# A change to a kernel

A Trainium2 kernel in raw Bass. Each change is traced through the code before it is run; then its result is given, and at the end why.

## The inputs

From the reference program:

~~~python
D_MODEL = 1024
BATCH = 1
SEQ = 256
DEPTH = 2
N_HEADS_A = 8
HEAD_DIM_A = 64
D_A = N_HEADS_A * HEAD_DIM_A
ATTN_PATTERNS = ((128, 1), (512, 4), (2048, 16))
ATTN_BLOCK = 128
NUM_BUCKETS = 32
MAX_DISTANCE = 2048
N_HEADS_M = 4
HEAD_DIM_M = 128
D_M = N_HEADS_M * HEAD_DIM_M
CONV_K = 4
MLSTM_CHUNK = 128
P_IN = 3 * D_A + 2 * D_M
D_FF = 2816
N_EXPERTS = 8
TOP_K = 2
D_FF_E = 3584
N_DENSE = (DEPTH + 1) // 2
N_MOE = DEPTH // 2
ALPHA = (2.0 * DEPTH) ** 0.25
BETA = (8.0 * DEPTH) ** -0.25
LN_EPS = 1e-5
CONV_CH = D_MODEL // 4
CONV_WIDTH = 31
MOBA_HEADS = 4
MOBA_HEAD_DIM = D_MODEL // 16
MOBA_WIDTH = MOBA_HEADS * MOBA_HEAD_DIM
MOBA_BLOCK = 256
MOBA_TOPK = 3
MOBA_Q_CHUNK = 64
GLA_HEADS = 4
GLA_WIDTH = D_MODEL // 2
GLA_DV = GLA_WIDTH // GLA_HEADS
GLA_DK = GLA_DV // 2
GLA_GATE_RANK = 16
GLA_TAU = 16.0
GLA_CHUNK = 32
MIX_WIDTH = CONV_CH + MOBA_WIDTH + GLA_WIDTH
FFN_CONV_WIDTH = 3
NORM_EPS = 1e-6
NEG_INF = -1e30
COL_A = 2 * CONV_CH
COL_B = 3 * MOBA_WIDTH
def setup_inputs(seed=0):
    out = dict(first_inputs(seed))
    for name, value in second_inputs(seed + 1).items():
        if name != "x":
            out[name + "_2"] = value
    return out
def setup_inputs(seed=0):
    import zlib
    import numpy as np
    out = dict(_drawn_inputs(seed))
    spreads = {}
    factors = {'b_gate': 8.0,
     'conv_b': 2.947,
     'm_norm_g': 6.485,
     'router_b': 7.921,
     'conv_b_2': 2.705,
     'conv_ln_b_2': 6.216,
     'gla_gate_b_2': 2.734,
     'ffn_conv_b_2': 3.057}
    for name, (base, spread) in spreads.items():
        noise = np.random.default_rng([zlib.crc32(name.encode()), seed]).standard_normal(out[name].shape)
        drawn = base * np.exp(spread * noise) if base else spread * noise
        out[name] = __import__('jax').numpy.asarray(drawn.astype(out[name].dtype))
    for name, factor in factors.items():
        out[name] = (out[name] * factor).astype(out[name].dtype)
    return out
~~~

## The kernel

This version passes the check below. Parts that the changes do not touch are left out, as marked.

~~~python
from contextlib import ExitStack
import numpy as np
import concourse.bass as bass
from concourse import mybir
ALU = mybir.AluOpType
ACT = mybir.ActivationFunctionType
F32 = mybir.dt.float32
F32R = mybir.dt.float32r
BF16 = mybir.dt.bfloat16
I32 = mybir.dt.int32
AX_X = mybir.AxisListType.X
P = 128
TT = 2
S = TT * P
D = 1024
KC = D // P
# ... lines 17 to 21 left out
HA, HDA = 8, 64
DA = HA * HDA
HM, HDM = 4, 128
DM = HM * HDM
# ... lines 26 to 31 left out
HB, HDB = 4, 64
# ... lines 33 to 38 left out
AHEAD = 2
# ... lines 40 to 44 left out
MOE_STEPS = D_FF_E // FFC
# ... lines 46 to 53 left out
SCATTER_STEP, PUT_STEP, DISPATCH_STEP = 2, 7, 9
QUARTERS = ((0, 0), (0, 1), (1, 0), (1, 1))
QUARTER_BANKS = (0, 1, 3, 0)
# ... lines 57 to 64 stand in the diff
NUM_BANK = (2, 6)
FROW = 32
ROWS1 = 40
CONV_B_COL, GATE_B_COL, GAIN_M_COL = 16, 20, 36
WO_UNITS = ((0, 256), (256, 256), (512, 256), (768, 128), (896, 128))
assert 10 + len(MERGE_UNITS) + len(WO_UNITS) == MIX1_UNITS
# ... lines 71 to 79 left out
def constants():
# ... lines 81 to 108 left out
    assert all(a.shape[1] == sum(g.values()) for a, g in zip(packed, GROUPS))
    return packed, onehot
class Count:
    def __init__(self, const, terms=()):
        self.const, self.terms = const, tuple(terms)
# ... lines 114 to 126 left out
    def turns(self, ring):
        assert all(k % ring == 0 for _, k in self.terms)
# ... lines 129 to 142 left out
def build(nc, A, out):
    ctx = ExitStack()
    with ctx:
        def sb(name, shape, dt=F32, scope=None):
            return (scope or ctx).enter_context(nc.sbuf_tensor(name, shape, dt))
        S_ = Signals(nc, ctx)
        bias_rows = nc.dram_tensor("bias_rows", (HA * BUCKET_W,), F32, kind="Internal").ap()
# ... lines 150 to 155 left out
        yA_hi = sb("yA_hi", [P, 4, S], F32R)
        yA_lo = sb("yA_lo", [P, 4, S], F32R)
        with ExitStack() as shared:
            wqk = sb("wqk", [P, 12, HDM], scope=shared)
# ... lines 160 to 162 left out
        stat = sb("stat", [P, 192])
        norm_gb = sb("norm_gb", [P, 2, D])
        K = {}
        def const_tile(name, group, scope=None):
            t = sb(name, [P, sum(group.values())], scope=scope)
# ... lines 168 to 174 left out
        with ExitStack() as b1:
            cst1 = const_tile("cst1", CONST1, b1)
            bias = sb("bias", [P, HA, S], scope=b1)
# ... lines 178 to 180 left out
            with ExitStack() as m1:
# ... lines 182 to 187 left out
                with ExitStack() as s:
                    wt0 = sb("wt0", [P, HM, S], scope=s)
                    wt1 = sb("wt1", [P, HM, P], scope=s)
                xmT = sb("xmT", [P, HM, CONV_K - 1 + S], scope=m1)
                xcT = sb("xcT", [P, HM, S], scope=m1)
                with ExitStack() as s:
                    pT1 = sb("pT1", [P, 2, 3, P], scope=s)
                    ht = sb("ht", [P, TT, HM, HDM], scope=s)
                qT = sb("qT", [P, HM, S], scope=m1)
                kT = sb("kT", [P, HM, S], scope=m1)
                with ExitStack() as s:
                    ga = sb("ga", [P, KC, S], scope=s)
                with ExitStack() as s:
                    bvec = sb("bvec", [HA, BUCKET_W], scope=s)
                    onehot_sb = sb("onehot_sb", [BUCKETS, BUCKET_W], scope=s)
                    relrow = sb("relrow", [BUCKETS, HA], scope=s)
                qmT = sb("qmT", [P, HM, S], scope=m1)
                kmT = sb("kmT", [P, HM, S], scope=m1)
                with ExitStack() as s:
                    gm = sb("gm", [P, KC, S], scope=s)
# ... lines 208 to 210 left out
                sc0 = sb("sc0", [P, HA, P], scope=m1)
                sc1 = sb("sc1", [P, HA, S], scope=m1)
                with ExitStack() as s:
                    vT = sb("vT_place", [P, HM, S], scope=s)
                zg = sb("zg", [P, TT, DM], scope=m1)
                vA = sb("vA", [P, TT, DM], scope=m1)
# ... lines 217 to 241 left out
        with ExitStack() as b2:
# ... lines 243 to 250 left out
            with ExitStack() as m2:
# ... lines 252 to 265 left out
                with ExitStack() as s:
                    qbT = sb("qbT", [P, 2, S], scope=s)
                    kbT = sb("kbT", [P, 2, S], scope=s)
                    vb = sb("vb", [P, TT, HB * HDB], scope=s)
                    sb0 = sb("sb0", [P, HB, P], scope=s)
                    sb1 = sb("sb1", [P, HB, S], scope=s)
                    pT2 = sb("pT2", [P, 2, 3, P], scope=s)
# ... lines 273 to 294 left out
        def bank(b, *shape):
            n = int(np.prod(shape))
            v = ps[:, b:b + -(-n // HALF), :].rearrange("p b n -> p (b n)")[:, 0:n]
            if len(shape) == 2:
                v = v.rearrange("p (a b) -> p a b", a=shape[0])
            if len(shape) == 3:
                v = v.rearrange("p (a b c) -> p a b c", a=shape[0], b=shape[1])
            return v
# ... lines 303 to 305 left out
        def _(sp):
            def load(u, src, width, passed=False):
# ... lines 308 to 311 left out
                dst = raw[:, slot, 0:width].rearrange("p (k n) -> p k n", k=src.shape[1])
                sp.dma_start(dst, src).then_inc(raw_landed[slot], 16)
# ... lines 314 to 343 left out
            def expert_step(item, e, before, j):
                _, at = moe_step(item, j)
# ... lines 346 to 364 left out
            with sp.Fori(0, 2) as L:
# ... lines 366 to 370 left out
                for m, (kind, c) in enumerate(MERGE_UNITS):
                    if kind in br:
                        load(u + (10 + m), columns(br[kind], HALF * c, HALF), UW)
                    else:
                        load(u + (10 + m), columns(w_gate, D * (kind == "gm") + 256 * c, 256), UW)
# ... lines 376 to 407 left out
        def _(pool):
# ... lines 409 to 414 left out
            pool.dma_start(bias_rows.rearrange("(h n) -> h n", h=HA), bvec[:]).then_inc(S_.bias_stored, 16)
            pool.wait_ge(S_.bias_stored, 16)
            pool.dma_start(shifted[:], bass.AP(tensor=bias_rows.tensor, offset=0, ap=[[1, P], [BUCKET_W, HA], [1, S]]))\
# ... lines 418 to 445 left out
            with pool.Fori(0, 2) as L:
# ... lines 447 to 452 left out
                p2 = lambda dst, src: pool.dma_start(dst, src).then_inc(S_.p2_loaded, 16)
# ... lines 454 to 463 left out
                p2(gain_b[:], over(A["moba_out_g_2"][L], HB * HDB))
# ... lines 465 to 469 left out
                def tap(k, dst):
                    for c in range(2):
                        pool.tensor_scalar(dst[:, c, :], avT[:, c, k:k + S], cols2[:, 2 * k + c:2 * k + c + 1], None, ALU.mult)
# ... lines 473 to 483 left out
        def _(pe):
            def unit_parts(u, k, n):
                pe.wait_ge(S_.lo_ready, u.value(plus=RAW + 1))
                slot = u.const % SPL
                return [w[:, slot, 0:k * n].rearrange("p (k n) -> p k n", k=k) for w in (w_hi, w_lo)]
            def product(out, lhs, rhs, first, last):
# ... lines 490 to 502 stand in the diff
                for t in range(TT):
                    for k, c in enumerate(chunks):
                        m = product(outs[t], [v[:, t * P:(t + 1) * P] for v in c], [v[:, k, :] for v in w],
# ... lines 506 to 508 left out
            yA_chunks = [(yA_hi[:, k, :], yA_lo[:, k, :]) for k in range(4)]
            yM_chunks = [(yM_hi[:, k, :], yM_lo[:, k, :]) for k in range(4)]
            def transpose_x(src, count):
                for b in range(4):
                    o = bank(4 + b, 2, TT, P)
                    for c in range(2):
                        for t in range(TT):
                            m = pe.transpose(o[:, c, t, :], src[:, t, (2 * b + c) * P:(2 * b + c + 1) * P], ident)
# ... lines 517 to 525 left out
            def feed_forward(u, steps, count, hh, hl, sig):
                def up(at, b):
                    project_T(at, b)
# ... lines 529 to 550 left out
                        down(at + 2, q, j + -1)
                for j in range(2 * pairs + 1, steps):
                    at = u + (2 + STEP * (j - 1))
# ... lines 554 to 561 stand in the diff
                    if h >= 2:
                        pe.wait_ge(s_ready, L * heads + (h - 1))
                    pe.transpose(o[:, 0, :], sc[0][:, h, :], ident)
                    pe.transpose(o[:, 1, :], sc[1][:, h, 0:P], ident)
                    pe.transpose(o[:, 2, :], sc[1][:, h, P:S], ident).then_inc(s_psum, 1)
                def values(h):
                    pe.wait_ge(s_ready, L * heads + (h + 1))
                    b, cols = pT[:, h % 2], slice(h * w, (h + 1) * w)
                    o0, o1 = [ps[:, b_, cols] for b_ in out_bank]
# ... lines 571 to 582 stand in the diff
                    for c in range(2):
                        for t in range(TT):
                            m = pe.transpose(o[:, c, t, :], src(t, 2 * b + c), ident)
                    m.then_inc(done, 1)
            def mixer1(L, u):
                def bank_free(g):
                    if g >= 2:
                        pe.wait_ge(S_.proj1_out, L * OUT1 + (g - 1))
                def T(n):
                    bank_free(n)
                    project_T(u + n, n % 2)
                def tok(n):
                    bank_free(n)
                    project_tok(u + n, [bank(n % 2, TT, 256)[:, t, :] for t in range(TT)], x_chunks, 256)
                def values():
                    pe.wait_ge(S_.p1_loaded, L * 96 + 96)
                    pe.sem_inc(S_.pe_passed, 1)
                    pe.wait_ge(S_.proj1_out, L * OUT1 + 2)
                    for h in range(HM):
                        pe.matmul(bank(2, HM, S)[:, h, :], wqk[:, 8 + h, :], xmT[:, h, CONV_K - 1:], start=True, stop=True)
                    for t in range(TT):
                        for h in range(HM):
                            at = CONV_K - 1 + t * P
                            m = pe.matmul(ps[:, 4 + t, h * P:(h + 1) * P], xmT[:, h, at:at + P], wqk[:, 8 + h, :],
                                          start=True, stop=True)
                    m.then_inc(S_.v_m_psum, 1)
                def relative_bias():
# ... lines 610 to 613 left out
                    for h in range(HA):
                        m = pe.matmul(bank(4, HA, S)[:, h, :], K["flip"], shifted[:, h, :], start=True, stop=True)
# ... lines 616 to 625 left out
                def gates():
                    pe.wait_ge(S_.qk_m_ready, L + 1)
                    for c in range(12):
                        m = pe.matmul(ps[0:FROW + 4, 6, 0:S], w_if[:, c, :], (qmT, kmT, vT)[c // 4][:, c % 4, :],
# ... lines 630 to 636 left out
                def early_scores():
                    pe.wait_ge(S_.proj1_out, L * OUT1 + 6)
                    for h in range(HA):
# ... lines 640 to 644 left out
                def late_scores():
                    pe.wait_ge(S_.scores1_in, L * 3 + 2)
# ... lines 647 to 653 left out
                def decay_columns():
# ... lines 655 to 661 left out
                    for h in range(HM):
                        m = pe.matmul(bank(6, HM, S)[:, h, :], ident[0:HM, h:h + 1].to_broadcast([HM, P]), rowu[:],
                                      start=True, stop=True)
# ... lines 665 to 678 stand in the diff
                            o = ps[:, NUM_BANK[t] + h // 2, (h % 2) * E1:(h % 2 + 1) * E1]
                            m = pe.matmul(o, wt0[:, h, t * P:(t + 1) * P], vme[:, 0, h, :], start=True, stop=t == 0)
                            if t:
                                m = pe.matmul(o, wt1[:, h, :], vme[:, 1, h, :], start=False, stop=True)
# ... lines 683 to 699 left out
                values()
# ... lines 701 to 709 left out
                tok(6)
                early_scores()
                input_rows()
                tok(7)
# ... lines 714 to 733 stand in the diff
                    if kind in ("ga", "gm"):
                        bank_free(g)
                        project_T(at, g % 2)
                        g += 1
                    else:
                        if (kind, c) == ("m", 0):
                            pe.wait_ge(S_.yT_lo_ready, L * 4 + 4)
                        if (kind, c) == ("m", 1):
                            pe.wait_ge(S_.gated_ready, L + 1)
                        branch(at, yA_chunks if kind == "a" else yM_chunks, BRANCH_BANK[kind, c])
                for n, (c0, w) in enumerate(WO_UNITS):
                    o = [ps[:, 2 * t + c0 // HALF, c0 % HALF:c0 % HALF + w] for t in range(TT)]
                    if n:
                        project_tok(u + (22 + n), o, x_chunks, w)
                        continue
# ... lines 749 to 872 left out
            def mixer2(L, u):
                pe.wait_ge(S_.xn_ready, L * 2 + 6)
                transpose_x(xn, L * 8 + 28)
                def bank_free(n):
                    if n >= 4:
                        pe.wait_ge(S_.proj2_out, L * 11 + (n - 3))
                def tok(n):
                    bank_free(n)
                    project_tok(u + n, [bank(n % 4, TT, 256)[:, t, :] for t in range(TT)], x_chunks, 256)
                def T(n):
                    bank_free(n)
                    project_T(u + n, n % 4)
# ... lines 885 to 898 left out
                tok(4)
# ... lines 900 to 905 left out
                for h in range(HB):
# ... lines 907 to 910 left out
                for h in range(HB):
# ... lines 912 to 918 left out
                T(6)
                tok(7)
                tok(8)
# ... lines 922 to 928 stand in the diff
                    for c in range(2):
                        m = pe.transpose(ps[:, 0, (2 * t + c) * P:(2 * t + c + 1) * P], kdT[:, c, t * P:(t + 1) * P], ident)
                m.then_inc(S_.kd_psum, 1)
# ... lines 932 to 938 left out
                pe.wait_ge(S_.pT2_ready, L * HB + HB)
# ... lines 940 to 995 left out
            pe.matmul(ps[0:HA, 0, 0:BUCKET_W], relrow[:], onehot_sb[:], start=True, stop=True).then_inc(S_.bvec_psum, 1)
# ... lines 997 to 1015 left out
        def _(act):
            def split(u, width=UW):
                act.wait_ge(raw_landed[u.const % RAW], u.turns(RAW).value(16, 16))
                act.wait_ge(S_.unit_used, u.value(plus=1))
                act.activation(w_hi[:, u.const % SPL, 0:width], raw[:, u.const % RAW, 0:width], ACT.Copy)\
                   .then_inc(S_.hi_ready, 1)
            def split_next(u):
                for n in range(AHEAD):
# ... lines 1024 to 1026 left out
            def x_parts(count):
                for b in range(4):
                    act.wait_ge(S_.xT_psum, count + b + 1)
                    act.activation(xT_hi[:, 2 * b:2 * b + 2, :], bank(4 + b, 2, S), ACT.Copy).then_inc(S_.xT_hi_ready, 1)
            def y_parts(first, dst, psum, count, done):
                for b in range(2):
                    act.wait_ge(psum, count + b + 1)
                    act.activation(dst[:, 2 * b:2 * b + 2, :], bank(first + b, 2, S), ACT.Copy).then_inc(done, 1)
# ... lines 1035 to 1037 left out
            def feed_forward(u, steps, count, hh, sig, gated):
                def step(j, at, odd, dyn, first):
# ... lines 1040 to 1044 left out
                    act.activation(hh[:, odd], sig["h"][:, odd].rearrange("p (c n) -> p c n", c=2), ACT.Copy)\
# ... lines 1046 to 1058 left out
            def conv2(at, odd, dyn, after):
                act.wait_ge(S_.h2_ready, dyn.value(plus=1))
                used(at)
                act.activation(u_a[:, odd, :, 2:], bank(4 + 2 * odd, 2, S), ACT.Copy).then_inc(S_.ua_ready, 1)
                split(after)
                used(at + 1)
                act.activation(u_g[:, odd, :, 2:], bank(5 + 2 * odd, 2, S), ACT.Copy).then_inc(S_.ug_ready, 1)
# ... lines 1066 to 1074 stand in the diff
                    out(n, xmT[:, 2 * n:2 * n + 2, CONV_K - 1:], bank(n, 2, S))
                act.wait_ge(S_.p1_cols_psum, L + 1)
                act.activation(cols1[:], ps[:, 7, 0:ROWS1], ACT.Copy).then_inc(S_.p1_cols_ready, 1)
# ... lines 1078 to 1080 left out
                act.activation(vT[:], bank(2, HM, S), ACT.Copy)
                for t in range(TT):
                    m = act.activation(vme[:, t, :, 0:HDM], bank(4 + t, HM, HDM), ACT.Copy)
# ... lines 1084 to 1087 left out
                for c in range(4):
                    m = act.activation(xcT[:, c, :], xcT[:, c, :], ACT.Silu, bias=cols1[:, CONV_B_COL + c:CONV_B_COL + c + 1])
# ... lines 1090 to 1094 left out
                act.activation(qmT[:], bank(2, HM, S), ACT.Copy)
                act.activation(kmT[:], bank(4, HM, S), ACT.Copy).then_inc(S_.qk_m_ready, 1)
# ... lines 1097 to 1099 left out
                act.activation(rowx[:], ps[0:FROW + 4, 6, 0:S], ACT.Identity, bias=b_if[:])
# ... lines 1101 to 1103 left out
                act.activation(rowe[:], rowe[:], ACT.Exp, scale=-1.0)
                act.drain()
                act.activation(rowe[:], rowe[:], ACT.Ln, bias=1.0).then_inc(S_.f_ln, 1)
                split(u + 9)
                out(6, vA[:, :, 0:256], bank(0, TT, 256))
                act.wait_ge(S_.smax1, L * 2 + 1)
                for h in range(HA):
                    m = act.activation(sc0[:, h, :], sc0[:, h, :], ACT.Exp, bias=stat[:, 160 + h:161 + h])
                m.then_inc(S_.expd1, 1)
                split(u + 10)
                out(7, vA[:, :, 256:512], bank(1, TT, 256))
# ... lines 1115 to 1124 stand in the diff
                    act.activation(wt0[:, h, P:S], bank(6, HM, S)[:, h, P:S], ACT.Exp, bias=stat[:, 16 + h:17 + h], scale=-1.0)
                for h in range(HM):
# ... lines 1127 to 1151 stand in the diff
                                               scale=cols1[:, GAIN_M_COL + c_:GAIN_M_COL + c_ + 1])
                            if c_ % 2:
                                m.then_inc(S_.yT_hi_ready, 1)
                    if kind in ("ga", "gm"):
                        used(u + (10 + m_))
                        v, b0 = (ga, GATE_B_COL) if kind == "ga" else (gm, GATE_B_COL + KC)
                        for i in range(2):
                            m = act.activation(v[:, 2 * c + i, :], bank(g % 2, 2, S)[:, i, :], ACT.Sigmoid,
# ... lines 1160 to 1165 stand in the diff
                for n, (c0, w) in enumerate(WO_UNITS):
                    k = n + AHEAD
                    split(u + (22 + k), KC * WO_UNITS[k][1] if k < len(WO_UNITS) else UW)
                layer_norm_root(L * 3 + 2)
                x_parts(L * 8 + 4)
            def layer_norm_root(count):
                square_root(S_.sqrt_in, S_.sqrt_out, count, stat[:, 120:122])
            def router():
                act.wait_ge(S_.rexp_in, 1)
                act.activation(rt[:, 0], rt[:, 0], ACT.Exp).then_inc(S_.rexp_out, 1)
            def experts(extra):
                def tokens(item):
                    act.wait_ge(S_.xg_psum, item.value(plus=1))
                    for b in range(2):
                        act.activation(xg_hi[:, 4 * b:4 * b + 4, :], bank(b, 4, P), ACT.Copy).then_inc(S_.xg_hi_ready, 1)
# ... lines 1181 to 1183 left out
                def hidden_part(n):
                    act.wait_ge(S_.heT_psum, n.value(plus=1))
                    act.activation(hT_hi[:, 0, 0, :], ps[:, 7, 0:S], ACT.Copy).then_inc(S_.heT_hi_ready, 1)
                def expert_out(last_unit):
                    used(last_unit)
                    act.activation(eo_hi[:], bank(4, D), ACT.Copy).then_inc(S_.eo_hi_ready, 1)
                def step(item, j, follows=True):
# ... lines 1191 to 1198 left out
                    if j == PUT_STEP + 1:
                        act.wait_ge(S_.put_psum, item.value(plus=1))
                        act.activation(put[:], bank(3, TT, P), ACT.Copy).then_inc(S_.put_ready, 1)
                def late(item, last):
                    for j in range(EARLY, MOE_STEPS):
                        step(item, j)
                    if not last:
                        _, at = moe_step(item, MOE_STEPS - 1)
                        used(at + 1)
                        tokens(item + 1)
                act.activation(stat[:, 5:6], ones[:, 0:1], ACT.Copy).then_inc(S_.silue_ready, 1)
                act.activation(stat[:, 7:8], ones[:, 0:1], ACT.Copy).then_inc(S_.put_ready, 1)
# ... lines 1211 to 1227 left out
            def mixer2(L, u):
                square_root(S_.sqrt2_in, S_.sqrt2_out, L * 5 + 1, stat[:, 120:122])
                x_parts(L * 8 + 16)
                def out(n):
                    split(u + (n + AHEAD))
                    used(u + n)
                out(0)
                act.activation(avT[:, :, CW - 1:], bank(0, 2, S), ACT.Copy).then_inc(S_.proj2_out, 1)
                out(1)
                act.activation(agT[:], bank(1, 2, S), ACT.Sigmoid).then_inc(S_.proj2_out, 1)
                act.wait_ge(S_.p2_cols_psum, L + 1)
                act.activation(cols2[:], ps[:, 7, 0:250], ACT.Copy).then_inc(S_.p2_cols_ready, 1)
                act.wait_ge(S_.g16_psum, L + 1)
                act.activation(gT[:], ps[0:16, 6, 0:S], ACT.Copy).then_inc(S_.g16_ready, 1)
                out(2)
                act.activation(qbT[:], bank(2, 2, S), ACT.Copy).then_inc(S_.proj2_out, 1)
                out(3)
                act.activation(kbT[:], bank(3, 2, S), ACT.Copy).then_inc(S_.proj2_out, 1)
                out(4)
                act.activation(vb[:], bank(0, TT, 256), ACT.Copy).then_inc(S_.proj2_out, 1)
                out(5)
                act.activation(qcT[:], bank(1, 2, S), ACT.Copy, scale=float(GDK) ** -0.5).then_inc(S_.proj2_out, 1)
                out(6)
                act.activation(kcT[:], bank(2, 2, S), ACT.Copy).then_inc(S_.proj2_out, 1)
                out(7)
                act.activation(vc[:, :, 0:256], bank(3, TT, 256), ACT.Copy).then_inc(S_.proj2_out, 1)
                act.wait_ge(S_.smax2, L + 1)
                act.activation(sb0[:], sb0[:], ACT.Exp)
                act.activation(sb1[:], sb1[:], ACT.Exp).then_inc(S_.expd2, 1)
# ... lines 1257 to 1259 left out
                act.activation(egT[:], egT[:], ACT.Exp, scale=-1.0)
                act.drain()
                act.activation(egT[:], egT[:], ACT.Ln, bias=1.0).then_inc(S_.gln_ready, 1)
                out(8)
                act.activation(vc[:, :, 256:512], bank(0, TT, 256), ACT.Copy).then_inc(S_.proj2_out, 1)
                act.wait_ge(S_.cum_ready, L + 1)
                act.activation(egT[:], cumT[:], ACT.Exp, scale=1.0 / TAU)
                act.activation(laT[:], cumT[:], ACT.Exp, scale=-1.0 / TAU)
                act.activation(dec[:], stat[:, 128:144].rearrange("p (c n) -> p c n", c=2), ACT.Exp, scale=1.0 / TAU)\
                   .then_inc(S_.gexp_ready, 1)
                act.wait_ge(S_.rest_ready, L + 1)
                act.activation(cumT[:], cumT[:], ACT.Exp, scale=1.0 / TAU).then_inc(S_.gexp_ready, 1)
# ... lines 1272 to 1275 left out
                for h in range(HB):
                    act.wait_ge(S_.pT2_psum, L * HB + (h + 1))
                    if h >= 2:
                        act.wait_ge(S_.pv2, L * HB + (h - 1))
                    act.activation(pT2[:, h % 2], bank(6 + h % 2, 3, P), ACT.Copy).then_inc(S_.pT2_ready, 1)
                square_root(S_.sqrt2_in, S_.sqrt2_out, L * 5 + 2, stat[:, 112:120])
                act.wait_ge(S_.yb_psum, L + 1)
                act.activation(yA_hi[:, 2:4, :], bank(6, 2, S), ACT.Copy).then_inc(S_.yT2_hi_ready, 1)
                act.wait_ge(S_.kd_psum, L + 1)
                act.activation(kd[:].rearrange("p t c n -> p (t c n)"), ps[:, 0, :], ACT.Copy).then_inc(S_.kd_ready, 1)
# ... lines 1286 to 1289 left out
                for c in range(2):
                    act.activation(cvT[:, c, :], cvT[:, c, :], ACT.Silu, scale=cols2[:, 64 + c:65 + c], bias=cols2[:, 66 + c:67 + c])
                act.drain()
                act.activation(yA_hi[:, 0:2, :], cvT[:], ACT.Copy).then_inc(S_.yT2_hi_ready, 1)
                act.wait_ge(S_.o_psum, L + 1)
                act.activation(rv[:], bank(5, 4, S), ACT.Square).then_inc(S_.osq_ready, 1)
                square_root(S_.sqrt2_in, S_.sqrt2_out, L * 5 + 4, stat[:, 96:104])
                for q in range(2):
                    act.wait_ge(S_.oc_ready, L * 2 + (q + 1))
                    act.activation(yM_hi[:, 2 * q:2 * q + 2, :], oc[:, 2 * q:2 * q + 2, :], ACT.Copy).then_inc(S_.yT2_hi_ready, 1)
                for n in range(4):
                    split(u + (11 + n + AHEAD))
# ... lines 1302 to 1304 left out
            act.activation(stat[:, 0:1], ones[:, 0:1], ACT.Copy).then_inc(S_.hi_ready, RAW)
            act.wait_ge(S_.bvec_psum, 1)
            act.activation(bvec[:], ps[0:HA, 0, 0:BUCKET_W], ACT.Copy).then_inc(S_.bvec_ready, 1)
# ... lines 1308 to 1331 left out
        def _(dve):
            def split(u, width=UW):
                dve.wait_ge(S_.hi_ready, u.value(plus=RAW + 1))
                dve.tensor_tensor(w_lo[:, u.const % SPL, 0:width], raw[:, u.const % RAW, 0:width],
                                  w_hi[:, u.const % SPL, 0:width].bitcast(F32), ALU.subtract).then_inc(S_.lo_ready, 1)
# ... lines 1337 to 1347 left out
            def y_parts(first, dst, hi, ready, count, done):
                for b in range(2):
                    dve.wait_ge(ready, count + b + 1)
                    dve.tensor_tensor(dst[:, 2 * b:2 * b + 2, :], bank(first + b, 2, S), hi[:, 2 * b:2 * b + 2, :].bitcast(F32),
                                      ALU.subtract).then_inc(done, 1)
            def col(a, n=1):
                return stat[:, a:a + n]
# ... lines 1355 to 1416 left out
            def less_max(sc, mx):
                dve.reduce_max(mx, sc, AX_X)
                dve.drain()
                return dve.tensor_tensor(sc, sc, spread(mx, 2, sc.shape[2]), ALU.subtract)
            def convolve1(L):
                dve.wait_ge(S_.proj1_out, L * OUT1 + 2)
                dve.wait_ge(S_.p1_cols_ready, L + 1)
                for k in range(CONV_K):
                    for c in range(HM):
                        src, w = xmT[:, c, k:k + S], cols1[:, 4 * k + c:4 * k + c + 1]
                        if k == 0:
                            m = dve.tensor_scalar(xcT[:, c, :], src, w, None, ALU.mult)
                        else:
                            m = dve.scalar_tensor_tensor(xcT[:, c, :], src, w, xcT[:, c, :], ALU.mult, ALU.add)
# ... lines 1431 to 1433 left out
            def mixer1(L, u):
                def biased(tile, heads, b, step):
                    dve.wait_ge(S_.scores1, L * 3 + step)
                    n, per = P * (tile + 1), len(heads) // 2
                    for q in range(2):
                        hs = slice(heads[0] + q, heads[-1] + 1, 2)
                        m = dve.scalar_tensor_tensor((sc0, sc1)[tile][:, hs, :], bank(b + q, per, n), HDA ** -0.5,
                                                     bias[:, hs, S - n:S], ALU.mult, ALU.add)
                    m.then_inc(S_.scores1_in, 1)
                def negative_max(sc, mx):
                    dve.drain()
                    dve.reduce_max(mx, sc, AX_X)
                    dve.drain()
                    dve.tensor_scalar(mx, mx, -1.0, None, ALU.mult).then_inc(S_.smax1, 1)
# ... lines 1448 to 1454 left out
                dve.memset(vme[:, :, :, HDM:], 1.0)
                split(u + 5)
                with dve.If(L == 0):
                    dve.wait_ge(S_.start_loaded, 32)
                    dve.wait_ge(S_.bias_psum, 1)
                    dve.tensor_tensor(bias[:], bank(4, HA, S), spread(K["winmask"], 1, HA), ALU.add).then_inc(S_.bias_done, 1)
# ... lines 1461 to 1474 left out
                dve.tensor_tensor_scan(rowu[:], unit, ps[0:HM, 6, S:2 * S], 0.0, ALU.mult, ALU.max)
                dve.drain()
                dve.tensor_tensor(rowm[:], rowx[0:HM, :], rowu[:], ALU.add).then_inc(S_.rows_ready, 1)
# ... lines 1478 to 1508 stand in the diff
                num = [ps[:, NUM_BANK[t] + h // 2, (h % 2) * E1:(h % 2) * E1 + HDM] for t, h in pairs]
                for t in range(TT):
                    for b in range(2):
                        dve.tensor_copy(col(32 + 4 * t + 2 * b, 2), ps[:, NUM_BANK[t] + b, HDM:2 * E1:E1])
# ... lines 1513 to 1524 left out
                var = col(56, 16).rearrange("p (i two) -> p i two", two=2)[:, :, 1:2].rearrange("p i o -> p (i o)")
                dve.tensor_tensor(col(48, 8), col(40, 8), col(40, 8), ALU.mult)
                dve.drain()
# ... lines 1528 to 1534 stand in the diff
                dve.tensor_tensor(col(48, 8), col(48, 8), col(40, 8), ALU.mult)
                dve.drain()
# ... lines 1537 to 1543 stand in the diff
                    dve.wait_ge(S_.xT_hi_ready, L * 12 + 4 + b + 1)
                    q = slice(2 * b, 2 * b + 2)
                    dve.tensor_tensor(xT_lo[:, q, :], ga[:, q, :], xT_hi[:, q, :].bitcast(F32), ALU.subtract)\
# ... lines 1547 to 1555 stand in the diff
                                                         cols1[:, GAIN_M_COL + c_:GAIN_M_COL + c_ + 1],
                                                         yM_hi[:, c_, :].bitcast(F32), ALU.mult, ALU.subtract)
                            if c_ % 2:
                                m.then_inc(S_.yT_lo_ready, 1)
                    if kind == "a":
                        used(at)
                        q = slice(4 * c, 4 * c + 4)
                        m = dve.tensor_tensor(ga[:, q, :], ga[:, q, :], bank(BRANCH_BANK[kind, c], 4, S), ALU.mult)
                        if c:
                            m.then_inc(S_.gated_ready, 1)
                    if kind == "m":
                        for half in range(2):
# ... lines 1568 to 1573 left out
                            dve.tensor_tensor(gm[:, q, :], gm[:, q, :], bank(BRANCH_BANK[kind, c] + half, 2, S), ALU.mult)
                            dve.drain()
                            dve.tensor_tensor(ga[:, q, :], ga[:, q, :], gm[:, q, :], ALU.add).then_inc(S_.merged_ready, 1)
# ... lines 1577 to 1579 left out
                for n, (c0, w) in enumerate(WO_UNITS):
                    k = n + AHEAD
# ... lines 1582 to 1586 left out
            def router():
# ... lines 1588 to 1609 left out
                dve.memset(stat[:, 6:7], 0.0).then_inc(S_.chosen_ready, 1)
# ... lines 1611 to 1627 left out
                dve.tensor_scalar(extra_sb[:], stat[0:1, 102:103], float(P), 1.0, ALU.is_gt, ALU.mult).then_inc(S_.extra_ready, 1)
# ... lines 1629 to 1634 left out
            def experts(extra):
# ... lines 1636 to 1677 left out
                dve.memset(stat[:, 6:7], 0.0).then_inc(S_.eo_lo_ready, 1)
# ... lines 1679 to 1705 left out
            def mixer2(L, u):
# ... lines 1707 to 1743 left out
                less_max(sb1[:], col(164, 4)).then_inc(S_.smax2, 1)
# ... lines 1745 to 1749 left out
                for n in range(6, 11):
                    if n == 8:
# ... lines 1752 to 1757 left out
                        dve.memset(stat[:, 0:1], 0.0).then_inc(S_.prob2, 2)
# ... lines 1759 to 1779 left out
                dve.wait_ge(S_.pv2, L * HB + HB)
# ... lines 1781 to 1830 left out
                dve.tensor_tensor(yA_lo[:, 0:2, :], cvT[:], yA_hi[:, 0:2, :].bitcast(F32), ALU.subtract).then_inc(S_.yT2_lo_ready, 1)
# ... lines 1832 to 1890 left out
            dve.memset(stat[:, 1:2], 0.0).then_inc(S_.h1_ready, 2)
            dve.memset(stat[:, 2:3], 0.0).then_inc(S_.h2_ready, 2)
            dve.memset(stat[:, 3:4], 0.0).then_inc(S_.lo_ready, RAW)
            dve.memset(stat[:, 4:5], 0.0).then_inc(S_.xn_ready, 1)
# ... lines 1895 to 1938 left out
~~~

## The check

Each version is built for the chip and then run in the instruction-level simulator with its race detector on. The run must end, and the outputs must be finite and agree with the reference within bounds. A version can fail by a data race, a semaphore race, a deadlock, NaN or inf, wrong values, a read of memory that it has not written, or a refusal by the build. The simulator fills memory that was never written with NaN and refuses most reads of bytes that still belong to an earlier tile. The race detector takes semaphore waits and drains, with what follows from them, as order. Queue order serves between TensorE's matmuls and transposes, except in the row-tile case below; on another engine it does not order a compute instruction's write after an earlier compute instruction's read, whatever the distance. It also counts as data races, when nothing orders them, two engines on one PSUM bank and 32-partition quadrant, reads included; two matmuls from different row tiles of one tiling mode into one bank and quadrant; and two Pool instructions in which different Q7 cores both read or both write the same 16 partitions, the cores being counted from each operand's start partition. A wait on an engine's compute instruction covers its earlier compute instructions. Most reads of SBUF or PSUM bytes last written under another tensor's name are refused, padding included.

## Change 1, to the kernel above

~~~diff
--- before.py
+++ after.py
@@ -57,8 +57,7 @@
 def moe_step(item, j):
     n = item * MOE_STEPS + j
     return n, n * STEP + (MOE_UNIT0 - 1)
-MERGE_UNITS = (("ga", 0), ("ga", 1), ("ga", 2), ("ga", 3), ("gm", 0), ("gm", 1), ("a", 0), ("gm", 2), ("gm", 3), ("a", 1),
-               ("m", 0), ("m", 1))
+MERGE_UNITS = tuple((kind, c) for kind, n in (("ga", 4), ("gm", 4), ("a", 2), ("m", 2)) for c in range(n))
 BRANCH_BANK = {("a", 0): 2, ("a", 1): 6, ("m", 0): 4, ("m", 1): 6}
 GATES = sum(kind in ("ga", "gm") for kind, _ in MERGE_UNITS)
 OUT1 = 10 + GATES
@@ -490,13 +489,15 @@
                 pe.matmul(out, lhs[0], rhs[0], start=first, stop=False)
                 pe.matmul(out, lhs[0], rhs[1], start=False, stop=False)
                 return pe.matmul(out, lhs[1], rhs[0], start=False, stop=last)
-            def project_T(u, b, lhsT=None):
+            def project_T(u, b, between=None):
                 w = unit_parts(u, KC, 256)
                 o = bank(b, 2, S)
                 for c in range(2):
                     for k in range(KC):
                         m = product(o[:, c, :], [v[:, k, c * P:(c + 1) * P] for v in w],
                                     [v[:, k, :] for v in (xT_hi, xT_lo)], k == 0, k == KC - 1)
+                    if between and c == 0:
+                        between()
                 m.then_inc(S_.unit_used, 1)
             def project_tok(u, outs, chunks, n):
                 w = unit_parts(u, len(chunks), n)
@@ -554,8 +555,8 @@
                     step_up(j, at, j % 2, count + j)
                     down(at + 2, (j - 1) % 2, count + (j - 1))
                 down(u + (STEP * steps - 1), (steps - 1) % 2, count + (steps - 1))
-            def attention_out(L, heads, sc, pT, v, names, pT_bank=(6, 7), out_bank=(4, 5)):
-                s_prob, s_psum, s_ready, s_pv = names
+            def attention(L, heads, sc, pT, v, names, pT_bank, out_bank):
+                s_psum, s_ready, s_pv = names
                 w = 64
                 def blocks(h):
                     o = bank(pT_bank[h % 2], 3, P)
@@ -571,12 +572,14 @@
                     pe.matmul(o0, b[:, 0, :], v[:, 0, cols], start=True, stop=True)
                     pe.matmul(o1, b[:, 1, :], v[:, 0, cols], start=True, stop=False)
                     pe.matmul(o1, b[:, 2, :], v[:, 1, cols], start=False, stop=True).then_inc(s_pv, 1)
-                pe.wait_ge(s_prob, L * 2 + 2)
-                for h in range(heads):
-                    blocks(h)
-                    if h:
-                        values(h - 1)
-                values(heads - 1)
+                def next_pair(pair):
+                    if pair:
+                        values(2 * pair - 2)
+                        values(2 * pair - 1)
+                    if 2 * pair < heads:
+                        blocks(2 * pair)
+                        blocks(2 * pair + 1)
+                return blocks, values, next_pair
             def to_T(src, done, first):
                 for b in range(2):
                     o = bank(first + b, 2, TT, P)
@@ -665,14 +668,15 @@
                     m.then_inc(S_.mu_psum, 1)
                 def mlstm_scores():
                     pe.wait_ge(S_.wt_ready, L + 1)
-                    pe.wait_ge(S_.pT1_ready, L * HA + HA)
-                    for h in range(HM):
-                        pe.matmul(bank(6, HM, S)[:, h, :], kmT[:, h, 0:P], qmT[:, h, :], start=True, stop=True)
+                    pe.wait_ge(S_.scores1_in, L * 3 + 3)
                     for h in range(HM):
                         m = pe.matmul(ps[:, 3, h * P:(h + 1) * P], kmT[:, h, P:S], qmT[:, h, P:S], start=True, stop=True)
                     m.then_inc(S_.sT_psum, 1)
+                    for h in range(HM):
+                        m = pe.matmul(bank(6, HM, S)[:, h, :], kmT[:, h, 0:P], qmT[:, h, :], start=True, stop=True)
+                    m.then_inc(S_.sT_psum, 1)
                 def numerators():
-                    pe.wait_ge(S_.sT_ready, L + 1)
+                    pe.wait_ge(S_.sT_ready, L * 2 + 2)
                     E1 = HDM + 1
                     for t in range(TT):
                         for h in range(HM):
@@ -714,20 +718,29 @@
                 late_scores()
                 decay_columns()
                 tok(8)
+                tok(9)
+                _, _, next_pair = attention(L, HA, (sc0, sc1), pT1, vA, (S_.pT1_psum, S_.pT1_ready, S_.pv1), (3, 4), (5, 2))
+                mlstm_scores()
                 pe.wait_ge(S_.am_ready, L + 1)
-                pe.wait_ge(S_.scores1_in, L * 3 + 3)
-                attention_out(L, HA, (sc0, sc1), pT1, vA, (S_.expd1, S_.pT1_psum, S_.pT1_ready, S_.pv1), (3, 4), (5, 2))
-                tok(9)
-                mlstm_scores()
-                pe.wait_ge(S_.ya1_ready, L + 1)
+                pe.wait_ge(S_.sT_ready, L * 2 + 1)
+                pe.wait_ge(S_.expd1, L * 2 + 2)
+                next_pair(0)
+                for n in range(2):
+                    bank_free(10 + n)
+                    project_T(u + (10 + n), n, lambda: next_pair(2 * n + 1))
+                    next_pair(2 * n + 2)
                 ya = ht[:].rearrange("p t h e -> p t (h e)")
-                to_T(lambda t, c: ya[:, t, c * P:(c + 1) * P], S_.yT_psum, 4)
-                g = 10
+                g = 12
                 for m_, (kind, c) in enumerate(MERGE_UNITS):
                     at = u + (10 + m_)
-                    if m_ == 1:
+                    if m_ < 2:
+                        continue
+                    if m_ == 3:
+                        pe.wait_ge(S_.ya1_ready, L + 1)
+                        to_T(lambda t, c: ya[:, t, c * P:(c + 1) * P], S_.yT_psum, 4)
+                    if m_ == 4:
                         numerators()
-                    if m_ == 4:
+                    if m_ == 7:
                         pe.wait_ge(S_.ym_ready, L + 1)
                         pe.wait_ge(S_.yT_lo_ready, L * 4 + 2)
                         to_T(lambda t, c: ht[:, t, c, :], S_.yT_psum, 4)
@@ -922,7 +935,13 @@
                 T(9)
                 T(10)
                 pe.wait_ge(S_.glog_in, L + 1)
-                attention_out(L, HB, (sb0, sb1), pT2, vb, (S_.prob2, S_.pT2_psum, S_.pT2_ready, S_.pv2))
+                blocks, values, _ = attention(L, HB, (sb0, sb1), pT2, vb, (S_.pT2_psum, S_.pT2_ready, S_.pv2), (6, 7), (4, 5))
+                pe.wait_ge(S_.prob2, L * 2 + 2)
+                for h in range(HB):
+                    blocks(h)
+                    if h:
+                        values(h - 1)
+                values(HB - 1)
                 pe.wait_ge(S_.qkg_ready, L + 1)
                 pe.wait_ge(S_.proj2_out, L * 11 + 11)
                 for t in range(TT):
@@ -1066,9 +1085,9 @@
                 act.wait_ge(S_.ca_ready, dyn.value(plus=1))
                 act.activation(c_a[:, odd], c_a[:, odd], ACT.Silu).then_inc(S_.silu2_ready, 1)
             def mixer1(L, u):
-                def out(n, dst, src):
+                def out(n, dst, src, func=ACT.Copy):
                     used(u + n)
-                    act.activation(dst, src, ACT.Copy).then_inc(S_.proj1_out, 1)
+                    act.activation(dst, src, func).then_inc(S_.proj1_out, 1)
                 x_parts(L * 8)
                 for n in range(2):
                     split(u + (n + AHEAD))
@@ -1115,10 +1134,6 @@
                 act.wait_ge(S_.am_psum, L + 1)
                 act.activation(stat[:, 16:24], ps[:, 2, 0:8], ACT.Copy)
                 act.activation(stat[:, 24:32], ps[:, 2, 8:16], ACT.Exp, scale=-1.0).then_inc(S_.am_ready, 1)
-                act.wait_ge(S_.smax1, L * 2 + 2)
-                for h in range(HA):
-                    m = act.activation(sc1[:, h, :], sc1[:, h, :], ACT.Exp, bias=stat[:, 168 + h:169 + h])
-                m.then_inc(S_.expd1, 1)
                 act.drain()
                 act.wait_ge(S_.wt_in, L + 1)
                 for h in range(HM):
@@ -1127,25 +1142,33 @@
                     act.activation(wt0[:, h, 0:P], wt0[:, h, 0:P], ACT.Exp, bias=stat[:, 16 + h:17 + h])
                     m = act.activation(wt1[:, h, :], wt1[:, h, :], ACT.Exp, bias=stat[:, 20 + h:21 + h])
                 m.then_inc(S_.wt_ready, 1)
+                act.wait_ge(S_.smax1, L * 2 + 2)
+                for h in range(HA):
+                    m = act.activation(sc1[:, h, :], sc1[:, h, :], ACT.Exp, bias=stat[:, 168 + h:169 + h])
+                m.then_inc(S_.expd1, 1)
                 split(u + 11)
-                out(8, zg[:, :, 0:256], bank(0, TT, 256))
-                for h in range(HA):
-                    act.wait_ge(S_.pT1_psum, L * HA + (h + 1))
-                    if h >= 2:
-                        act.wait_ge(S_.pv1, L * HA + (h - 1))
-                    act.activation(pT1[:, h % 2], bank(3 + h % 2, 3, P), ACT.Copy).then_inc(S_.pT1_ready, 1)
+                out(8, zg[:, :, 0:256], bank(0, TT, 256), ACT.Sigmoid)
                 split(u + 12)
-                out(9, zg[:, :, 256:512], bank(1, TT, 256))
-                act.drain()
-                act.activation(zg[:], zg[:], ACT.Sigmoid).then_inc(S_.zg_ready, 1)
-                y_parts(4, yA_hi, S_.yT_psum, L * 4, S_.yT_hi_ready)
+                out(9, zg[:, :, 256:512], bank(1, TT, 256), ACT.Sigmoid)
+                def pT_pair(pair):
+                    for h in (2 * pair, 2 * pair + 1):
+                        act.wait_ge(S_.pT1_psum, L * HA + (h + 1))
+                        if h >= 2:
+                            act.wait_ge(S_.pv1, L * HA + (h - 1))
+                        act.activation(pT1[:, h % 2], bank(3 + h % 2, 3, P), ACT.Copy).then_inc(S_.pT1_ready, 1)
+                pT_pair(0)
+                pT_pair(1)
                 g = 10
                 for m_, (kind, c) in enumerate(MERGE_UNITS):
-                    if m_ and m_ + AHEAD >= 3:
+                    if m_:
                         split(u + (10 + m_ + AHEAD))
-                    if m_ == 2:
+                    if m_ == 1:
+                        pT_pair(3)
+                    if m_ == 3:
+                        y_parts(4, yA_hi, S_.yT_psum, L * 4, S_.yT_hi_ready)
+                    if m_ == 5:
                         square_root(S_.sqrt_in, S_.sqrt_out, L * 3 + 1, stat[:, 48:56])
-                    if m_ == 4:
+                    if m_ == 7:
                         for c_ in range(HM):
                             act.wait_ge(S_.yT_psum, L * 4 + 3 + c_ // 2)
                             m = act.activation(yM_hi[:, c_, :], bank(4, HM, S)[:, c_, :], ACT.Copy,
@@ -1160,6 +1183,8 @@
                                                bias=cols1[:, b0 + 2 * c + i:b0 + 2 * c + i + 1])
                         m.then_inc(S_.proj1_out, 1)
                         g += 1
+                    if m_ == 0:
+                        pT_pair(2)
                 for b in range(4):
                     act.wait_ge(S_.merged_ready, L * 4 + b + 1)
                     act.activation(xT_hi[:, 2 * b:2 * b + 2, :], ga[:, 2 * b:2 * b + 2, :], ACT.Copy).then_inc(S_.xT_hi_ready, 1)
@@ -1478,31 +1503,34 @@
                 negative_max(sc0[:], col(160, 8))
                 split(u + 10)
                 biased(1, range(4, 8), 4, 3)
-                negative_max(sc1[:], col(168, 8))
                 dve.wait_ge(S_.mu_psum, L + 1)
                 mu = bank(6, HM, S)
                 dve.scalar_tensor_tensor(wt0[:, :, 0:P], mu[:, :, 0:P], -1.0, spread(K["future"], 1, HM), ALU.mult, ALU.add)
                 dve.scalar_tensor_tensor(wt1[:], mu[:, :, P:S], -1.0, spread(K["future"], 1, HM), ALU.mult, ALU.add)\
                    .then_inc(S_.wt_in, 1)
+                negative_max(sc1[:], col(168, 8))
+                dve.wait_ge(S_.wt_ready, L + 1)
+                dve.wait_ge(S_.sT_psum, L * 2 + 1)
+                dve.scalar_tensor_tensor(wt1[:], bank(3, HM, P), HDM ** -0.5, wt1[:], ALU.mult, ALU.mult).then_inc(S_.sT_ready, 1)
+                dve.wait_ge(S_.sT_psum, L * 2 + 2)
+                dve.scalar_tensor_tensor(wt0[:], bank(6, HM, S), HDM ** -0.5, wt0[:], ALU.mult, ALU.mult).then_inc(S_.sT_ready, 1)
                 split(u + 11)
                 for t, sc in enumerate((sc0, sc1)):
                     dve.wait_ge(S_.expd1, L * 2 + t + 1)
                     dve.reduce_sum(col(176 + 8 * t, 8), sc[:], AX_X)
+                split(u + 12)
                 dve.drain()
                 dve.reciprocal(col(176, 16), col(176, 16))
+                split(u + 13)
                 dve.drain()
                 dve.wait_ge(S_.pv1, L * HA + HA)
                 for t, b in enumerate((5, 2)):
                     m = dve.tensor_tensor(ht[:, t].rearrange("p h e -> p (h e)").rearrange("p (h e) -> p h e", h=HA),
                                           bank(b, HA, HDA), spread(col(176 + 8 * t, 8), 2, HDA), ALU.mult)
                 m.then_inc(S_.ya1_ready, 1)
-                split(u + 12)
-                dve.wait_ge(S_.sT_psum, L + 1)
-                dve.wait_ge(S_.wt_ready, L + 1)
-                dve.scalar_tensor_tensor(wt0[:], bank(6, HM, S), HDM ** -0.5, wt0[:], ALU.mult, ALU.mult)
-                dve.scalar_tensor_tensor(wt1[:], bank(3, HM, P), HDM ** -0.5, wt1[:], ALU.mult, ALU.mult).then_inc(S_.sT_ready, 1)
+                split(u + 14)
                 y_parts(4, yA_lo, yA_hi, S_.yT_hi_ready, L * 4, S_.yT_lo_ready)
-                split(u + 13)
+                split(u + 15)
                 dve.wait_ge(S_.num_psum, L + 1)
                 E1 = HDM + 1
                 pairs = [(t, h) for t in range(TT) for h in range(HM)]
@@ -1528,7 +1556,7 @@
                 dve.tensor_tensor(col(48, 8), col(48, 8), var, ALU.mult)
                 dve.drain()
                 dve.tensor_scalar(col(48, 8), col(48, 8), LN_EPS, None, ALU.add).then_inc(S_.sqrt_in, 1)
-                split(u + 14)
+                split(u + 16)
                 dve.wait_ge(S_.sqrt_out, L * 3 + 1)
                 dve.reciprocal(col(48, 8), col(48, 8))
                 dve.drain()
@@ -1537,7 +1565,7 @@
                 for i, (t, h) in enumerate(pairs):
                     dve.tensor_scalar(ht[:, t, h, :], num[i], col(56 + 2 * i), col(48 + i), ALU.subtract, ALU.mult)
                 dve.drain()
-                dve.wait_ge(S_.zg_ready, L + 1)
+                dve.wait_ge(S_.proj1_out, L * OUT1 + 10)
                 dve.tensor_tensor(ht[:].rearrange("p t h e -> p t (h e)"), ht[:].rearrange("p t h e -> p t (h e)"), zg[:], ALU.mult)\
                    .then_inc(S_.ym_ready, 1)
                 def low(b):
@@ -1547,9 +1575,9 @@
                        .then_inc(S_.xT_lo_ready, 1)
                 for m_, (kind, c) in enumerate(MERGE_UNITS):
                     at = u + (10 + m_)
-                    if m_ + AHEAD >= 5:
+                    if m_ + AHEAD >= 7:
                         split(at + AHEAD)
-                    if m_ == 4:
+                    if m_ == 7:
                         for c_ in range(HM):
                             dve.wait_ge(S_.yT_hi_ready, L * 4 + 3 + c_ // 2)
                             m = dve.scalar_tensor_tensor(yM_lo[:, c_, :], bank(4, HM, S)[:, c_, :],
~~~

### Trace

1. Hunks in order.
   - `MERGE_UNITS` becomes ga0-3, gm0-3, a0, a1, m0, m1.
   - `project_T` takes `between`, called after c=0.
   - `attention_out` becomes `attention`, returning `blocks`, `values`, `next_pair`.
   - `mlstm_scores` fills bank 3 first, then banks 6-7, with two `sT_psum` increments. It waits for `scores1_in` instead of `pT1_ready`.
   - PE `mixer1`: `tok(9)` and `mlstm_scores` come first, heads are woven into units 10-11, and `to_T`, `numerators` and the second `to_T` move to m_=3, 4, 7.
   - `mixer2` spells out the old loop.
   - ACT: `out` takes a function, the sc1 Exp moves behind `wt_ready`, zg is a direct Sigmoid, `pT_pair` is added and merge positions move.
   - DVE: `negative_max(sc1)`, the wt products and the splits move. `zg_ready` becomes `proj1_out` 10.

2. Do counts still agree? There are still 8 gates, so `OUT1` = 18. The SP loads iterate the same `MERGE_UNITS`, so unit contents follow. PE handles units 10 and 11 as ga0 and ga1 in banks 0 and 1, then g=12. ACT starts at g=10 and steps once per gate: 10→bank 0, 11→1, 12→0, up to 17→1. `bank_free(10)` waits for 9 (`out(8)`), `bank_free(12)` for 11 (ga0), `bank_free(17)` for 16. Each names the last reader of that bank.

3. Heads. PE runs `next_pair(0)`: blocks 0, 1. In unit 10, `next_pair(1)`: values 0, 1, blocks 2, 3. After it, `next_pair(2)`: values 2, 3, blocks 4, 5. In unit 11, `next_pair(3)`: values 4, 5, blocks 6, 7. Last, `next_pair(4)`: values 6, 7, no blocks. The lambda reads n at call time, inside the same iteration. Between halves of unit 10 the c=0 group is closed, and c=1's start clears bits only, so bank 0's data stand (the Trainium skill, PSUM: `first_mm` clears bits, not data).

4. Can ACT and PE block each other there? ACT does pairs 0 and 1, then waits for unit 10. PE needs ready 1, 2 for values 0, 1 and blocks 2, 3, then finishes unit 10 without pair 1. ACT evacuates bank 0, does pair 2, then `split(u+13)`, pair 3, then waits for unit 11. PE needs ready 5, 6 inside unit 11, and 7, 8 after it. Each comes earlier on ACT. Slot h%2 is rewritten only after `pv1` h-1, meaning values(h-2). Blocks h waits for ready h-1, meaning the copy of h-2 from that bank.

5. Are the front waits circular? `tok(9)` needs `proj1_out` 8, `out(7)`, which precedes ACT's am copies. DVE issues `wt_in` before `negative_max(sc1)`. ACT gives `wt_ready`, then waits for `smax1` 2. DVE waits for `wt_ready` after giving smax1. PE gives both `sT_psum` increments before waiting for `sT_ready` 1 and `expd1` 2. DVE's `split(u+11)` follows, served by ACT after its sc1 Exp. No cycle.

6. Splits. ACT: 11, 12, then m_=1→13, 2→14, 3→15, 4→16, 5→17. DVE: 11, 12, 13, 14, 15, 16, then m_=5→17, without a gap or repeat. DVE 13 waits for ACT 13, which needs pair 2 and unit 10; PE needs only DVE 10 and 11 for these. DVE 14 waits for ACT m_=2, which waits for units already supplied. DVE 15 lies after `y_parts` low; PE's unit 13 needs split 13 only. DVE 16 waits for ACT m_=4, before the m_=5 `square_root`. ACT's 17 before the root needs at most unit 14 or so used, and PE's unit 14 needs DVE 14 and `proj1_out` 13. The ring sizes `RAW` and `SPL` are left out; AHEAD stays 2, so the ring distance is not enlarged.

7. PSUM banks. Bank 3 as scores: `scores1_in` 3 covers the biased reads. It becomes a pT bank after `sT_ready` 1, DVE's wt1 product. Banks 6-7 held mu, read by DVE (`wt_in`) and ACT (`wt_ready`); PE waits for `wt_ready`. Bank 2 held am until `am_ready`. `to_T` takes banks 4-5: bank 4 is freed by `pT1_ready` 8 and bank 5 by `ya1_ready`. Numerators take 2-3 and 6-7: bank 2 follows `ya1_ready`, bank 3 the pT waits, 6-7 `sT_ready` 2. a0 enters 2-3 after `ym_ready`, behind DVE's last `num` read.

8. Does the reused SBUF hold? `ga` was scoped where `qmT` and `kmT` now stand (2048 floats each way). ACT's first ga write waits for unit 10, after both score groups on PE. TensorE matmuls complete in program order per the Trainium skill's TensorE page, so those reads are over. `gm` overlays `sc0` and part of `sc1`; gm0 is at m_=4, where unit 14 follows `ya1_ready`, thus DVE's sums and all PE transposes. `ht`/`pT1` overlay `qT`/`kT`; their writes follow later PE results. `zg` overlays `vT`, read by the gates before unit 8.

9. Is zg complete when multiplied? ten `out` increments make `proj1_out` 10 `out(9)`, and an ACT wait covers `out(8)` too. The removed in-place Sigmoid took its drain; the new direct one has no ACT read-after-write on zg. Sigmoid from PSUM to SBUF is legal.

10. Products of wt: they read wt after `wt_ready`. Numerators wait for `L * 2 + 2`, matching two increments by DVE. The reciprocal stays fenced by drains on both sides despite the inserted splits. ACT's moved sc1 Exp still waits for `smax1` 2, and the drain guarding stat 16:24 remains ahead of the wt Exps.

11. Merge tail. At m_=7 yT counts are 3, 4 after 1, 2, as before. DVE's a0 reads ga after `yT_hi_ready`, later on ACT than ga3. gm3 is written at m_=7, before ACT's split 20, which DVE awaits at m_=8; gm is thus ordered before m0. m0 still waits for `yT_lo_ready` 4 and m1 for `gated_ready`.

12. Mixer2 keeps banks (6,7), (4,5), the `prob2` wait and the old order. Hidden waits on `zg_ready` or `sT_*` cannot be judged. The riskiest new access is ACT's early ga write over qmT, closed by `used(u + 10)` behind `mlstm_scores`. The forecast is that the version passes.

Verdict before the run: it passes the check (chance of passing: 85 in 100).

### Result

The version passed the check. It also gave the right result on a Trainium2 chip.

## Why change 1 passed

A near version failed with a data race:

~~~text
RaceCondition: Single-core race (core 0)
READ(stat) without proper synchronization with prior op WRITE(stat) which is DVE instruction #59, but this READ is only synchronized with DVE instructions through #57.
Prior Instruction I-8967 : DVE TensorReduce wait:S[expd1]>=R[DVE_tmp_8964] out=[dt.float32@stat_set+176:[[192, 128], [1, 8]]] in=[dt.float32@sc0_set:[[1024, 128], [128, 8], [1, 128]]] op=AluOpType.add axis=AxisListType.X 
Current Instruction I-8976 : DVE Reciprocal out=[dt.float32@stat_set+176:[[192, 128], [1, 16]]] in=[dt.float32@stat_set+176:[[192, 128], [1, 16]]] 
~~~

From that version to this one (the hunks that bear on the fault; 8 others are left out):

~~~diff
--- before.py
+++ after.py
@@ -1514,6 +1520,8 @@
                     dve.reduce_sum(col(176 + 8 * t, 8), sc[:], AX_X)
                 split(u + 12)
+                dve.drain()
                 dve.reciprocal(col(176, 16), col(176, 16))
                 split(u + 13)
+                dve.drain()
                 dve.wait_ge(S_.pv1, L * HA + HA)
                 for t, b in enumerate((5, 2)):
~~~

The most fragile place is DVE's handling of `stat` columns 176 to 191. Two `reduce_sum` instructions write them, `dve.reciprocal(col(176, 16), col(176, 16))` reads and rewrites them, and the `ht` products read them. The change puts `split(u + 12)` and `split(u + 13)` between these. The splits wait on ACT's `hi_ready`, which does not show that DVE's own earlier writes have finished. The two `dve.drain()` lines, one directly before the reciprocal and one before the `pv1` wait, keep the order.

The near version lacked both drains. Its message names I-8967, the `TensorReduce` over `sc0_set` into `stat_set+176`, and I-8976, the `Reciprocal`. The write is DVE #59, while the read is synchronized only through #57. That is the missing first drain. The missing second drain would leave the `ht` products' read of these columns unordered in the same way; no run shows it.

The deciding rule is the check's: waits and drains count as order. The Trainium skill's VectorE page also says that a same-engine read-after-write is unsafe without a semaphore. It measured one intervening DVE op as removing the stale read, and the near version had the `split(u + 12)` subtraction in between, so no run shows harm on a chip from that version. The moved mLSTM scores and `wt` products hold through `wt_ready`, `scores1_in` and the two-step `sT_psum` and `sT_ready` counts.

The trace in hindsight. Step 10 decided it: "The reciprocal stays fenced by drains on both sides despite the inserted splits", which matches the printed lines and is exactly what the near version lacked. Step 12 ranked the `ga` write over `qmT` as riskiest instead; that access is closed too. Step 6's "at most unit 14 or so used" was a guess, since `RAW`, `SPL` and `used` are left out. Step 8 leaned on left-out lines for the `gm` placement and for the position of `gates`. Step 12 left open hidden waits on `zg_ready` or `sT_*`. The passing run settles these doubts for this version.

To carry over. When weight splits are moved in between a DVE reduction, its reciprocal and the product that uses it, check that a drain or a covering wait still stands between each write and its read. A wait on another engine's semaphore that does not follow from the write gives no such order.
